# Moving the pooled-branch stores to the sync queue, with a rescheduled GLU-phase load sequence for y tiles, gate weights and GLU weights

A Trainium2 kernel in raw Bass, reviewed for correctness before it was run.

## The reference

~~~python
import math
import jax, jax.numpy as jnp
from jax import lax
import numpy as np
D_MODEL = 2048
BATCH = 1
SEQ = 1024
DEPTH = 1
CTX_LEN = 256
GRID_W = 64
MIX_WIDTH = D_MODEL
POOL_WIDTH = MIX_WIDTH // 2
SSM_WIDTH = MIX_WIDTH - POOL_WIDTH
POOL_WINDOWS = (2, 4, 8, 16)
POOL_GROUPS = len(POOL_WINDOWS)
POOL_GROUP_W = POOL_WIDTH // POOL_GROUPS
SSM_GROUP_CH = 16
SSM_GROUPS = SSM_WIDTH // SSM_GROUP_CH
SSM_STATE = 64
DT_MIN = 1e-3
DT_MAX = 1e-1
EPS = 1e-6
kernel_name = "hybrid_pool_s5_prefix_dit_block"
def _rmsnorm(v, g):
    v32 = v.astype(jnp.float32)
    out = v32 * lax.rsqrt(jnp.mean(v32 * v32, axis=-1, keepdims=True) + EPS)
    return (out * g.astype(jnp.float32)).astype(v.dtype)
def _centred_window_mean(v, window, axis):
    n = v.shape[axis]
    pad = [(0, 0)] * v.ndim
    pad[axis] = (1, 0)
    cs = jnp.pad(jnp.cumsum(v.astype(jnp.float32), axis=axis), pad)
    t = jnp.arange(n)
    lo = jnp.clip(t - window // 2, 0, n)
    hi = jnp.clip(t + window - window // 2, 0, n)
    s = jnp.take(cs, hi, axis=axis) - jnp.take(cs, lo, axis=axis)
    shape = [1] * v.ndim
    shape[axis] = n
    cnt = (hi - lo).astype(jnp.float32).reshape(shape)
    return (s / cnt).astype(v.dtype)
def _pool_mix(u, pool_w, pool_scale, axes):
    outs = []
    for g, w in enumerate(POOL_WINDOWS):
        ug = u[..., g * POOL_GROUP_W:(g + 1) * POOL_GROUP_W]
        m = ug
        for ax in axes:
            m = _centred_window_mean(m, w, ax)
        outs.append(jnp.einsum('...c,cd->...d', m - ug, pool_w[g]))
    return jnp.concatenate(outs, axis=-1) * pool_scale
def _linear_combine(left, right):
    a_l, b_l = left
    a_r, b_r = right
    return a_l * a_r, a_r * b_l + b_r
def _s5_scan(u, lam_re, lam_im, log_dt, b_re, b_im, h0, reverse):
    bsz, n = u.shape[0], u.shape[1]
    lam = lax.complex(lam_re.astype(jnp.float32), lam_im.astype(jnp.float32))
    dt = jnp.exp(log_dt.astype(jnp.float32))[:, None]
    a_bar = jnp.exp(lam * dt)
    b = lax.complex(b_re.astype(jnp.float32), b_im.astype(jnp.float32))
    b_bar = ((a_bar - 1.0) / lam)[..., None] * b
    ug = u.astype(jnp.float32).reshape(bsz, n, SSM_GROUPS, SSM_GROUP_CH)
    bu = lax.complex(jnp.einsum('blgh,gnh->blgn', ug, b_bar.real),
                     jnp.einsum('blgh,gnh->blgn', ug, b_bar.imag))
    first = n - 1 if reverse else 0
    bu = bu.at[:, first].add(a_bar * h0)
    a = jnp.broadcast_to(a_bar, bu.shape)
    _, hs = lax.associative_scan(_linear_combine, (a, bu), reverse=reverse, axis=1)
    return hs
def _s5_readout(hs, c_re, c_im):
    y = (jnp.einsum('blgn,ghn->blgh', hs.real, c_re.astype(jnp.float32))
         - jnp.einsum('blgn,ghn->blgh', hs.imag, c_im.astype(jnp.float32)))
    return y.reshape(hs.shape[0], hs.shape[1], SSM_WIDTH)
def _merge_branches(pool_out, u_ssm, hs_f, hs_b, z, c_re, c_im, d_skip, glu_w, glu_b, out_w):
    y = (_s5_readout(hs_f, c_re[0], c_im[0]) + _s5_readout(hs_b, c_re[1], c_im[1])).astype(u_ssm.dtype)
    y = jax.nn.gelu(y + d_skip * u_ssm)
    y1, y2 = jnp.split(y @ glu_w + glu_b, 2, axis=-1)
    ssm_out = y1 * jax.nn.sigmoid(y2)
    branch = jnp.concatenate([pool_out, ssm_out], axis=-1) * jax.nn.silu(z)
    return branch @ out_w
def _layer(x, ctx, c, c_ctx, ada_w, ada_b, norm_g, in_w, pool_w, pool_scale,
           lam_re, lam_im, log_dt, b_re, b_im, c_re, c_im, d_skip, glu_w, glu_b, out_w, update_ctx):
    bsz, seq = x.shape[0], x.shape[1]
    rows = seq // GRID_W
    shift, scale, gate = jnp.split(jax.nn.silu(c) @ ada_w + ada_b, 3, axis=-1)
    shift_c, scale_c, gate_c = jnp.split(jax.nn.silu(c_ctx) @ ada_w + ada_b, 3, axis=-1)
    h = _rmsnorm(x, norm_g) * (1.0 + scale[:, None]) + shift[:, None]
    hc = _rmsnorm(ctx, norm_g) * (1.0 + scale_c) + shift_c
    uc_ssm = hc @ in_w[:, POOL_WIDTH:MIX_WIDTH]
    zeros_h = jnp.zeros((bsz, SSM_GROUPS, SSM_STATE), jnp.complex64)
    hs_cf = _s5_scan(uc_ssm, lam_re[0], lam_im[0], log_dt[0], b_re[0], b_im[0], zeros_h, False)
    hs_cb = _s5_scan(uc_ssm, lam_re[1], lam_im[1], log_dt[1], b_re[1], b_im[1], zeros_h, True)
    if update_ctx:
        uc_pool = hc @ in_w[:, :POOL_WIDTH]
        zc = hc @ in_w[:, MIX_WIDTH:]
        pool_c = _pool_mix(uc_pool, pool_w, pool_scale, (1,))
        mix_c = _merge_branches(pool_c, uc_ssm, hs_cf, hs_cb, zc, c_re, c_im, d_skip, glu_w, glu_b, out_w)
        ctx = ctx + gate_c * mix_c
    proj = h @ in_w
    u_pool = proj[..., :POOL_WIDTH]
    u_ssm = proj[..., POOL_WIDTH:MIX_WIDTH]
    z = proj[..., MIX_WIDTH:]
    grid = u_pool.reshape(bsz, rows, GRID_W, POOL_WIDTH)
    pool_out = _pool_mix(grid, pool_w, pool_scale, (1, 2)).reshape(bsz, seq, POOL_WIDTH)
    hs_f = _s5_scan(u_ssm, lam_re[0], lam_im[0], log_dt[0], b_re[0], b_im[0], hs_cf[:, -1], False)
    hs_b = _s5_scan(u_ssm, lam_re[1], lam_im[1], log_dt[1], b_re[1], b_im[1], hs_cb[:, 0], True)
    mix = _merge_branches(pool_out, u_ssm, hs_f, hs_b, z, c_re, c_im, d_skip, glu_w, glu_b, out_w)
    x = x + gate[:, None] * mix
    return x, ctx
def setup_inputs(seed: int = 0) -> dict:
    key = jax.random.key(seed)
    k = jax.random.split(key, 24)
    nrm = jax.random.normal
    D, G, N, H = D_MODEL, SSM_GROUPS, SSM_STATE, SSM_GROUP_CH
    n_idx = jnp.arange(N, dtype=jnp.float32)
    return {
        "x": nrm(k[0], (BATCH, SEQ, D), jnp.float32),
        "c": nrm(k[1], (BATCH, D), jnp.float32),
        "ctx": nrm(k[2], (BATCH, CTX_LEN, D), jnp.float32),
        "c_ctx": nrm(k[3], (D,), jnp.float32),
        "ada_w": nrm(k[4], (DEPTH, D, 3 * D), jnp.float32) * (0.5 * D ** -0.5),
        "ada_b": 0.01 * nrm(k[5], (DEPTH, 3 * D), jnp.float32),
        "norm_g": 1.0 + 0.01 * nrm(k[6], (DEPTH, D), jnp.float32),
        "in_w": nrm(k[7], (DEPTH, D, 2 * MIX_WIDTH), jnp.float32) * D ** -0.5,
        "pool_w": nrm(k[8], (DEPTH, POOL_GROUPS, POOL_GROUP_W, POOL_GROUP_W), jnp.float32) * POOL_GROUP_W ** -0.5,
        "pool_scale": 1.0 + 0.1 * nrm(k[9], (DEPTH, POOL_WIDTH), jnp.float32),
        "s5_lam_re": -0.5 + 0.01 * nrm(k[10], (DEPTH, 2, G, N), jnp.float32),
        "s5_lam_im": jnp.pi * n_idx + 0.01 * nrm(k[11], (DEPTH, 2, G, N), jnp.float32),
        "s5_log_dt": jax.random.uniform(k[12], (DEPTH, 2, G), jnp.float32,
                                        minval=math.log(DT_MIN), maxval=math.log(DT_MAX)),
        "s5_b_re": nrm(k[13], (DEPTH, 2, G, N, H), jnp.float32) * (2 * H) ** -0.5,
        "s5_b_im": nrm(k[14], (DEPTH, 2, G, N, H), jnp.float32) * (2 * H) ** -0.5,
        "s5_c_re": nrm(k[15], (DEPTH, 2, G, H, N), jnp.float32) * N ** -0.5,
        "s5_c_im": nrm(k[16], (DEPTH, 2, G, H, N), jnp.float32) * N ** -0.5,
        "s5_d": nrm(k[17], (DEPTH, SSM_WIDTH), jnp.float32),
        "glu_w": nrm(k[18], (DEPTH, SSM_WIDTH, 2 * SSM_WIDTH), jnp.float32) * SSM_WIDTH ** -0.5,
        "glu_b": 0.01 * nrm(k[19], (DEPTH, 2 * SSM_WIDTH), jnp.float32),
        "out_w": nrm(k[20], (DEPTH, MIX_WIDTH, D), jnp.float32) * MIX_WIDTH ** -0.5,
        "final_g": 1.0 + 0.01 * nrm(k[21], (D,), jnp.float32),
    }
def reference(x, c, ctx, c_ctx, ada_w, ada_b, norm_g, in_w, pool_w, pool_scale,
              s5_lam_re, s5_lam_im, s5_log_dt, s5_b_re, s5_b_im, s5_c_re, s5_c_im, s5_d,
              glu_w, glu_b, out_w, final_g):
    for i in range(DEPTH):
        x, ctx = _layer(x, ctx, c, c_ctx, ada_w[i], ada_b[i], norm_g[i], in_w[i], pool_w[i], pool_scale[i],
                        s5_lam_re[i], s5_lam_im[i], s5_log_dt[i], s5_b_re[i], s5_b_im[i],
                        s5_c_re[i], s5_c_im[i], s5_d[i], glu_w[i], glu_b[i], out_w[i],
                        update_ctx=(i < DEPTH - 1))
    return _rmsnorm(x, final_g)
_drawn_inputs = setup_inputs
def setup_inputs(seed=0):
    import zlib
    import numpy as np
    out = dict(_drawn_inputs(seed))
    spreads = {}
    factors = {'ctx': 64.0,
     'c_ctx': 64.0,
     'ada_b': 8.0,
     'norm_g': 31.402,
     'pool_scale': 4.068,
     's5_lam_re': 64.0,
     's5_lam_im': 54.392,
     's5_log_dt': 64.0,
     's5_b_re': 64.0,
     's5_b_im': 64.0,
     's5_c_re': 64.0,
     's5_c_im': 64.0,
     'glu_b': 64.0,
     'final_g': 29.898}
    for name, (base, spread) in spreads.items():
        noise = np.random.default_rng([zlib.crc32(name.encode()), seed]).standard_normal(out[name].shape)
        drawn = base * np.exp(spread * noise) if base else spread * noise
        out[name] = __import__('jax').numpy.asarray(drawn.astype(out[name].dtype))
    for name, factor in factors.items():
        out[name] = (out[name] * factor).astype(out[name].dtype)
    return out
~~~

## The kernel before

This version passed the check below.

Parts that the change does not touch are left out, as marked.

~~~python
import math
from contextlib import ExitStack
import numpy as np
import concourse.bass as bass
from concourse import mybir
D = 2048
T = 1024
TC = 256
GW = 64
GR = T // GW
PW = D // 2
SW = D // 2
WINDOWS = (2, 4, 8, 16)
PGW = PW // len(WINDOWS)
SG, SH, SN = 64, 16, 64
KT = D // 128
L = 8
CX, CC = T // L, TC // L
SEQC = CX + CC
XC = SEQC + CC
GQ = 4
NQ = SG // GQ
EPS = 1e-6
NB = 512
LANES = 2 * L - 1
JP = L + 2
V_C, V_CC, V_ADAB, V_NG, V_GLUB, V_PS, V_END = 0, 16, 32, 80, 96, 112, 120
def hybrid_block(nc, x, c, ctx_in, c_ctx, ada_w, ada_b, norm_g, in_w, pool_w, pool_scale,
# ... lines 29 to 31 left out
    ALU = mybir.AluOpType
    ACT = mybir.ActivationFunctionType
    ds = bass.ds
    es = ExitStack()
    with es:
        def sem(name):
            return es.enter_context(nc.semaphore(name))
        def scratch(name, shape):
            kind = "ExternalOutput" if debug else "Internal"
            return nc.dram_tensor(name, shape, f32, kind=kind).ap()
# ... lines 42 to 44 left out
        up_scr = scratch("up_scr", [PW, T])
        pb_scr = scratch("pb_scr", [PW, T])
        yo_scr = scratch("yo_scr", [T, D])
        p_scr = scratch("p_scr", [NQ, 2, L, 2, GQ, SN])
        b_scr = scratch("b_scr", [NQ, 2, SH, 2, GQ, SN])
        ctab = scratch("ctab", [128, SG, 3, SH])
        qtab = scratch("qtab", [128, SG, 2, JP])
        btab = scratch("btab", [128, SG, 2, SH])
        BASE = 16512
        HI, LO, RAW = BASE, BASE + 65536, BASE + 131072
        WHI, WLO = RAW + 8192, RAW + 16384
        SMALL = RAW + 24576
        WK = SMALL + 2528
# ... lines 58 to 94 left out
        SA, SB = HI + 49152, RAW
# ... lines 96 to 114 left out
        WORK_BYTES = 46464
# ... lines 116 to 123 left out
        X = work("X", [128, GQ, XC])
        PT = work("PT", [128, 2, GQ * SN])
        BT = work("BT", [128, 2, GQ * SN])
        H = work("H", [128, GQ, 2, CX])
        M = work("M", [128, GQ, L * SH])
        CQ = work("CQ", [128, GQ, 3, SH])
        QQ = work("QQ", [128, GQ, 2, JP])
        BZ = work("BZ", [128, 2, GQ, 2, SH])
        E = work("E", [128, 2, 2, GQ * SN])
        TG = work("TG", [128, 2, 256])
        F = work("F", [128, GQ, 2, JP, SH])
        yst = at("yst", [128, GQ, CX], w_[0])
        strip = work("strip", [SH, GQ, LANES, SH])
        R = work("R", [128, GQ, 2, SEQC])
        TV = work("TV", [128, 2, GQ * JP * SH])
        G = work("G", [128, GQ, 2, SEQC])
        y_in = [at(f"y_in{s}", [128, T], WK + (3072, 15424)[s]) for s in range(2)]
        gate_buf = [at(f"gate_buf{s}", [128, D], HI + 32768 + 8192 * s) for s in range(4)]
        sg = at("sg", [128, T], WK + 12288)
        z_in = at("z_in", [128, T], WK + 4096)
        bf = at("bf", [128, T], WK)
        zp_in = [at(f"zp_in{s}", [128, T], WK + (8192, 45056)[s]) for s in range(2)]
        up_in = [at(f"up_in{s}", [128, 2, T], (WK + 16384, LO + 57344)[s]) for s in range(2)]
        inv_in = at("inv_in", [128, T], WK + 24576)
        PA = at("PA", [128, 2048], WK + 28672)
        PB = at("PB", [128, 2048], WK + 36864)
# ... lines 150 to 159 left out
        S = {}
        def sm(name):
            if name not in S:
                S[name] = es.enter_context(nc.semaphore(name))
            return S[name]
        START = {"bank_free0": 1, "bank_free1": 1, "strip_evicted": 1, "s_read": 1, "y_evicted": 1, "pool_evicted": 1,
                 "zst_stored0": 16, "zst_stored1": 16, "zst_stored2": 16, "zst_stored3": 16, "y_done": 1, "yst_stored": 16, "hs_ready": 1,
                 "s_done": 1, "y_ready": 1, "y_added": 1, "skipped": 1}
        def past(name, n):
            return sm(name), n + START[name]
        ps = es.enter_context(nc.psum_tensor("ps", [128, 8, NB], f32))
        block = es.enter_context(nc.Block())
        PROJ = 12
        T_SSM, T_Z, T_POOL, T_GLU, T_OUT, T_END = 0, 16, 48, 64, 80, 112
        G_SSM, G_Z, G_POOL, G_GLU = 0, 4, 12, 16
        OUT_ORDER = (4, 5, 6, 0, 1, 2, 3, 7)
# ... lines 176 to 182 left out
        def _(sp):
# ... lines 184 to 187 left out
            def apart(semaphore, value):
                sp.wait_ge(semaphore, value)
                sp.sem_inc(sm("sp_passed"), 1)
            def ada_load(k, piece, s, buf=ada_buf):
                sp.dma_start(buf[s][:, :].unsqueeze(1), ada_rows[:, ds(k, 1), piece * D:(piece + 1) * D]) \
                    .then_inc(sm(f"ada_loaded{s}"), 16)
            for s in range(4):
                ada_load(s // 2, s % 2, s)
            with sp.Fori(1, 8) as i:
                for s in range(4):
                    apart(sm("ada_used"), i * 4 + (s - 3))
                    ada_load(i * 2 + s // 2, s % 2, s)
            def raw_free(t):
                apart(sm("w_lo_ready"), t - 1)
# ... lines 202 to 204 left out
            for j in range(4):
# ... lines 206 to 209 left out
                in_tile(PW, j, j % 2)
            with sp.Fori(1, 4) as i:
                for j in range(4):
                    raw_free(i * 4 + (T_SSM + j))
# ... lines 214 to 242 left out
                                 strip[:, :, L - 1 - t_:2 * L - 1 - t_, :].rearrange("p g a b -> p g (a b)")).then_inc(sm("m_loaded"), 16)
            def store_y(q):
                for g in range(GQ):
                    sp.dma_start(y_q[ds(q, 1), :, :, g, :].rearrange("o t h c -> (o t) h c"), yst[:, g, :]) \
                        .then_inc(sm("yst_stored"), 16)
            sp.sem_inc(sm("yst_stored"), START["yst_stored"])
            for j in range(3):
                proj_tile(0, j)
            sp.wait_ge(sm("w_used"), T_Z)
            sp.wait_ge(sm("u_stored"), 16 * 4)
            sp.wait_ge(sm("p_stored"), 16 * 24)
            load_powers(0, 0)
            load_u(0)
            load_c(0)
            sp.wait_ge(sm("e_ready"), 1)
            load_powers(0, 1)
            sp.wait_ge(sm("bz_zeroed"), 1)
            load_b(0)
            def proj_block(i, last):
                for j in range(PROJ):
                    a, r = divmod(j, 3)
                    q = i * 4 + a
                    more = not last or a < 3
                    if r == 2:
                        apart(*past("strip_evicted", q + 1))
                        lay_taps(q)
                    if not last or j < 9:
                        proj_tile(i, j + 3)
                    elif j == 9:
                        glu_tile_pair(0)
                    if last and j == PROJ - 1:
                        sp.wait_ge(sm("w_used"), T_GLU - 1)
                        for s in range(2):
                            ada_load(s, 2, s, gate_buf)
                        sp.wait_ge(sm("e_ready"), 2 * NQ)
                        sp.wait_ge(*past("s_done", NQ))
                        for k in range(2):
                            sp.dma_start(y_in[k][:, :], y_scr.rearrange("(k p) t c -> k p (t c)", p=128)[k]).then_inc(sm(f"y_loaded{k}"), 16)
                    if r == 0 and more:
                        apart(sm("e_ready"), q * 2 + 2)
                        load_powers(q + 1, 0)
                    if r == 1 and more:
                        apart(sm("e_ready"), q * 2 + 3)
                        load_powers(q + 1, 1)
                        apart(sm("f_ready"), q + 1)
                        load_c(q + 1)
                    if r == 2:
                        if more:
                            load_b(q + 1)
                            apart(*past("skipped", q + 1))
                            load_u(q + 1)
                        if last and a == 3:
                            sp.wait_ge(sm("w_used"), T_GLU)
                            for n in (2, 3):
                                ada_load(n, 2, n, gate_buf)
                        apart(*past("y_evicted", q + 1))
                        store_y(q)
            def glu_tile_pair(i):
                for h, col in enumerate((SW, 0)):
                    raw_free(i * 2 + (T_GLU + h))
                    sp.dma_start(w_raw[h][:, :].rearrange("p (b n) -> p b n", b=8),
                                 glu_tiles[:, :, ds(i * 128 + col, 128)]).then_inc(sm(f"w_loaded{h}"), 16)
            with sp.Fori(0, 3) as i:
                proj_block(i, False)
            proj_block(3, True)
            y_rows = y_scr.rearrange("(k p) t c -> k p (t c)", p=128)
            def load_y(k):
                sp.dma_start(y_in[k % 2][:, :], y_rows[k]).then_inc(sm(f"y_loaded{k % 2}"), 16)
            sp.wait_ge(*past("yst_stored", NQ * 64))
            for k in range(2, 8):
                sp.wait_ge(*past("y_ready", k - 1))
                load_y(k)
                sp.wait_ge(sm("ada_used"), 32 + k - 1)
                ada_load(k + 2, 2, (k + 2) % 4, gate_buf)
            for n in range(10, 16):
                sp.wait_ge(sm("ada_used"), 32 + n - 3)
                ada_load(n, 2, n % 4, gate_buf)
            with sp.Fori(1, 8) as i:
                glu_tile_pair(i)
            with sp.Fori(0, 4) as i:
                for j, a in enumerate(OUT_ORDER):
                    raw_free(i * 8 + (T_OUT + j))
                    sp.dma_start(w_raw[j % 2][:, :].rearrange("p (b n) -> p b n", b=2),
                                 out_tiles[:, a, :, ds(i * NB, NB)]).then_inc(sm(f"w_loaded{j % 2}"), 16)
            for tok in range(8):
                sp.wait_ge(sm("out_a_ready" if tok % 2 == 0 else "out_v_ready"), tok // 2 + 1)
                sp.dma_start(out[0, 128 * tok:128 * (tok + 1), 0:3 * NB], yfin[tok // 4][:, tok % 4, :]).then_inc(sm("stored"), 16)
                sp.wait_ge(sm("out_b_ready"), tok + 1)
                sp.dma_start(out[0, 128 * tok:128 * (tok + 1), 3 * NB:], yb[:, tok, :]).then_inc(sm("stored"), 16)
            sp.wait_ge(sm("stored"), 16 * 16)
        @block.tensor
        def _(pe):
            pe.sem_inc(sm("y_done"), START["y_done"])
            pe.sem_inc(sm("s_done"), START["s_done"])
            def x_transposes(i, s):
                pe.wait_ge(sm("xn_ready"), i + 1)
                for kb in range(4):
                    b = kb % 2
                    n = 2 * i + kb // 2
                    if n > 0:
                        pe.wait_ge(sm(f"tr_evicted{b}"), n)
                    for r in range(4):
                        k = 4 * kb + r
                        mm = pe.transpose(ps[:, 2 + b, 128 * r:128 * (r + 1)], x_tile[s][:, 128 * k:128 * (k + 1)], ident[:, :])
                    mm.then_inc(sm(f"tr_done{b}"), 1)
            def ada_matmuls(n, k, piece, s, first, last):
                pe.wait_ge(sm(f"ada_loaded{s}"), 16 * (n // 4 + 1))
                for q in range(4):
                    mm = pe.matmul(ps[32 * q:32 * q + 2, piece, :], cs[:, k, :], ada_buf[s][:, NB * q:NB * (q + 1)],
                                   start=first, stop=last)
                mm.then_inc(sm("ada_used"), 1)
            pe.wait_ge(sm("ident_ready"), 2)
            pe.wait_ge(sm("vecs_loaded"), 16 * len(vec_src))
            pe.transpose(ps[:, 7, 0:V_END], vecs[:, :], ident[0:V_END, 0:V_END]).then_inc(sm("vT_done"), 1)
            pe.wait_ge(sm("d_rep_ready"), 1)
            pe.transpose(ps[:, 6, 0:SG], d_rep[:, :, :].rearrange("g t h -> g (t h)"), ident[0:SG, 0:SG]).then_inc(sm("vT_done"), 1)
            pe.wait_ge(sm("cs_ready"), 1)
            for n in range(32):
                ada_matmuls(n, n // 2, n % 2, n % 4, n < 2, n >= 30)
                if n % 2 == 1 and n // 2 < 10:
                    x_transposes(n // 2, (n // 2) % 2)
                if n == 21:
                    pe.wait_ge(sm("pw_ready"), 1)
                    blocks = [pw_[:, j, ri, :] for j in range(L + 1) for ri in range(2)]
                    blocks += [b_bar[:, h, ri, :] for h in range(SH) for ri in range(2)]
                    blocks += [pp[w][:, :] for w in ("wr", "wi", "r8")]
                    rounds = [blocks[0:8], blocks[8:16], blocks[16:18]] + [blocks[18 + 8 * r:26 + 8 * r] for r in range(4)] + [blocks[50:53]]
                    for r, blk in enumerate(rounds):
                        if r > 0:
                            pe.wait_ge(sm("pf_evicted"), r)
                            pe.wait_ge(sm("pbk_evicted"), r)
                        for i_, src in enumerate(blk):
                            for d_ in range(2):
# ... lines 376 to 406 left out
            def in_tile(t, s, j, g, ctx):
# ... lines 408 to 426 left out
                mm.then_inc(sm("w_used"), 1)
            with pe.Fori(0, 4) as i:
                for j in range(4):
                    in_tile(i * 4 + (T_SSM + j), j % 2, j, i + G_SSM, True)
# ... lines 431 to 462 left out
            pe.wait_ge(*past("bank_free1", G_Z))
            with pe.Fori(0, 4) as i:
                for j in range(PROJ):
                    in_tile(i * PROJ + (T_Z + j), j % 2, j % 4, i * 3 + (G_Z + j // 4), False)
                    (ssm_states, ssm_strips, ssm_readout)[j % 3](i * 4 + j // 3)
            def pool_matmuls(g):
                up = up_in[(g + 1) % 2]
                pe.wait_ge(sm("diff_ready"), g * 2 + 2)
                pe.wait_ge(sm("pw_loaded"), g * 16 + 16)
                pe.wait_ge(*past("pool_evicted", g))
                for mo in range(2):
                    for n in range(2):
# ... lines 475 to 478 left out
            def gate_matmuls(n):
                pe.wait_ge(sm(f"ada_loaded{n % 4}"), 16 * (8 + n // 4 + 1))
                for q in range(4):
                    mm = pe.matmul(ps[32 * q:32 * q + 1, 7, :], cs[:, n, 0:1], gate_buf[n % 4][:, NB * q:NB * (q + 1)],
                                   start=n == 0, stop=n == 15)
                mm.then_inc(sm("ada_used"), 1)
            def glu_group(i, first=False):
                for h in range(2):
                    pe.wait_ge(sm("w_lo_ready"), i * 2 + (T_GLU + h + 1))
                    pe.wait_ge(*past(f"bank_free{1 - h}", i + G_GLU))
                    for k in range(8):
# ... lines 490 to 497 left out
                        if first:
                            gate_matmuls(8 * h + k)
            pe.wait_ge(*past("s_read", NQ))
            glu_group(0, True)
            pe.wait_ge(*past("skipped", NQ))
            pe.wait_ge(sm("gate_row_ready"), 1)
            pool_matmuls(0)
            glu_group(1)
            pool_matmuls(1)
            for g, first, end in ((2, 2, 5), (3, 5, 7)):
                with pe.Fori(first, end) as i:
                    glu_group(i)
                pool_matmuls(g)
            glu_group(7)
            pe.wait_ge(*past("pool_evicted", 4))
            pe.wait_ge(sm("ones_ready"), 1)
            for q in range(4):
                mm = pe.matmul(ps[:, 4 + q, :], ones[32 * q:32 * q + 1, :], gate_row[32 * q:32 * q + 1, :], start=True, stop=True)
            mm.then_inc(sm("gate_done"), 1)
            with pe.Fori(0, 4) as i:
                for j, a_ in enumerate(OUT_ORDER):
                    pe.wait_ge(sm("w_lo_ready"), i * 8 + (T_OUT + j + 1))
# ... lines 520 to 540 left out
        def _(act):
# ... lines 542 to 573 left out
            for s in range(2):
                x_evict(s, cT, 128 * s)
                x_norm(2 + s, s, 8 + 4 * s, 32)
            with act.Fori(0, 3) as i:
                for s in range(2):
                    x_evict(i * 2 + (2 + s), xT, i * 256 + 128 * s)
# ... lines 580 to 612 left out
            act.dma_start(ctab, c_st[:, :, :, :]).then_inc(sm("params_stored"), 16)
            act.wait_ge(sm("ada_used"), 32)
            for q in range(4):
                e_ = act.activation(ada_row[32 * q:32 * q + 2, :, :], ps[32 * q:32 * q + 2, 0:2, :], ACT.Copy)
            e_.then_inc(sm("ada_row_ready"), 1)
            def h_split(ks):
                with act.Fori(*ks) as k:
                    act.wait_ge(sm("h_scaled"), k + 1)
                    act.activation(act_hi[:, ds(k, 1), :], xT[:, ds(k, 1), :], ACT.Copy).then_inc(sm("h_hi_ready"), 1)
# ... lines 622 to 650 left out
            u_evict(0)
            with act.Fori(1, 4) as i:
                tiles(T_SSM, 4, i, (1, 2, 3, 4))
                u_evict(i)
# ... lines 655 to 672 left out
            def taps(q):
                act.wait_ge(sm("strip_done"), q + 1)
                act.wait_ge(*past("yst_stored", q * 64))
                act.activation(strip[:, :, :, :].rearrange("p (b g) a c -> p b (g a c)", b=2),
                               ps[0:SH, 4:6, 0:2 * LANES * SH], ACT.Copy).then_inc(sm("strip_evicted"), 1)
            def readout(q):
                act.wait_ge(*past("skipped", q + 1))
                act.activation(yst[:, :, :].rearrange("p g c -> p (g c)"), yst[:, :, :].rearrange("p g c -> p (g c)"),
                               ACT.Gelu_apprx_tanh).then_inc(sm("y_evicted"), 1)
            with act.Fori(0, 4) as i:
                for j in range(PROJ):
                    q = i * 4 + j // 3
# ... lines 685 to 691 left out
            act.wait_ge(sm("w_used"), T_GLU)
            with act.Fori(0, 4) as i:
                for s in range(2):
                    act.wait_ge(sm(f"y_loaded{s}"), i * 16 + 16)
# ... lines 696 to 720 left out
            branch_hi(0, True)
            with act.Fori(1, 7) as i:
                glu_group(i)
                branch_hi(i, True)
# ... lines 725 to 743 left out
            square_sums(0, 0)
            with act.Fori(1, 3) as i:
                tiles(T_OUT, 8, i, range(1, 9))
                square_sums(i, i * 8)
# ... lines 748 to 754 left out
        def _(dve):
            dve.sem_inc(sm("s_read"), START["s_read"])
            dve.sem_inc(sm("pool_evicted"), START["pool_evicted"])
            dve.sem_inc(sm("hs_ready"), START["hs_ready"])
            dve.sem_inc(sm("y_ready"), START["y_ready"])
# ... lines 760 to 766 left out
            class repeat:
                def __init__(self, lo, hi, per):
                    self.lo, self.hi, self.per, self.f = lo, hi, per, dve.Fori(lo, hi)
                def __enter__(self):
                    i = self.f.__enter__()
# ... lines 772 to 780 left out
            TT, TS, STT = dve.tensor_tensor, dve.tensor_scalar, dve.scalar_tensor_tensor
# ... lines 782 to 806 left out
            for s in range(2):
                x_scale(s, s)
                x_evict(s, cT, 128 * s)
            with repeat(1, 5, 2 * 12) as i:
                for s in range(2):
                    x_scale(i * 2 + s, s)
                    x_evict(i * 2 + s, xT, i * 256 + (128 * s - 256))
            P = {n_: t[:, :] for n_, t in pp.items()}
            def exp(dst, x_, n_, r_, p_, bits):
                MAGIC = 12582912.0
# ... lines 817 to 826 left out
            def reduce_angle(dst, x_, n_):
                MAGIC = 12582912.0
# ... lines 829 to 929 left out
            def h_split(lo_, hi_):
                with dve.Fori(lo_, hi_) as k:
                    TS(xT[:, ds(k, 1), :], xT[:, ds(k, 1), :], gmul[:, ds(k, 1), 0], modT[:, 0, ds(k, 1), 0],
                       ALU.mult, ALU.add).then_inc(sm("h_scaled"), 1)
# ... lines 934 to 951 left out
            dve.sem_inc(sm("tabs_free"), 1)
            with dve.Fori(1, 4) as i:
                tiles(T_SSM, 4, i, (1, 2, 3, 4))
            dve.wait_ge(sm("w_used"), T_Z)
# ... lines 956 to 1002 left out
            def skip(q):
# ... lines 1004 to 1008 left out
                e_.then_inc(sm("skipped"), 1)
            with repeat(0, 4, 4 * (6 + 9 + 6)) as i:
                for j in range(PROJ):
                    if j % 3 == 2:
                        states(i * 4 + j // 3)
                    tiles(T_Z, PROJ, i, (j + 1,))
                    (c_powers, recurrence, skip)[j % 3](i * 4 + j // 3)
            with dve.Fori(0, 4) as i:
                for s in range(2):
                    dve.wait_ge(sm("y_hi_ready"), i * 2 + s + 1)
                    TT(act_lo[:, ds(i * 2 + s, 1), :], y_in[s][:, :].unsqueeze(1), act_hi[:, ds(i * 2 + s, 1), :].bitcast(f32),
                       ALU.subtract).then_inc(sm("y_ready"), 1)
            def glu_group(i):
# ... lines 1022 to 1029 left out
                if isinstance(i, int) and i == 0:
                    dve.wait_ge(sm("gbias_loaded"), 16)
                    dve.wait_ge(sm("ada_used"), 48)
                    for q in range(4):
                        rows = slice(32 * q, 32 * q + 1)
# ... lines 1035 to 1046 left out
            def pool_evict(g):
                dve.wait_ge(sm("pool_done"), g * 2 + 2)
                dve.wait_ge(sm("zp_loaded"), g * 32 + 32)
                for mo in range(2):
                    for n in range(2):
                        e_ = STT(up_in[(g + 1) % 2][:, mo, NB * n:NB * (n + 1)], ps[:, 4 + 2 * mo + n, :], vT[:, ds(g * 2 + (V_PS + mo), 1)],
                                 zp_in[mo][:, NB * n:NB * (n + 1)], ALU.mult, ALU.mult)
                e_.then_inc(sm("pool_evicted"), 1)
            glu_group(0)
            pool_evict(0)
            glu_group(1)
            pool_evict(1)
            for g, first, end in ((2, 2, 5), (3, 5, 7)):
                if g == 3:
                    dve.wait_ge(sm("bp_stored"), 48)
                with dve.Fori(first, end) as i:
                    glu_group(i)
                pool_evict(g)
# ... lines 1065 to 1096 left out
            out_evict(0)
            with dve.Fori(1, 3) as i:
                tiles(T_OUT, 8, i, range(1, 9))
                out_evict(i)
# ... lines 1101 to 1127 left out
        def _(gp):
            TT = gp.tensor_tensor
# ... lines 1130 to 1134 left out
            class repeat:
                def __init__(self, lo, hi, per):
                    self.lo, self.hi, self.per, self.f = lo, hi, per, gp.Fori(lo, hi)
                def __enter__(self):
                    i = self.f.__enter__()
# ... lines 1140 to 1153 left out
            for s in range(2):
                gp.dma_start(x_tile[s][:, :], ctx_in[0, 128 * s:128 * (s + 1), :]).then_inc(sm(f"xt_loaded{s}"), 16)
            with gp.Fori(0, 4) as i:
                for s in range(2):
                    gp.wait_ge(sm("tr_done0"), i * 4 + 2 * s + 2)
# ... lines 1159 to 1167 left out
                for g in range(GQ):
                    rows = slice(64 * d_ + g, 64 * d_ + 64, GQ)
                    src = pw_[rows, 0:L, :, :] if d_ == 1 else pw_[rows, L - 1::-1, :, :]
                    for ri in range(2):
                        gp.dma_start(p_scr[:, d_, :, ri, g, :], src[:, :, ri, :]).then_inc(sm("p_stored"), 16)
                    gp.dma_start(b_scr[:, d_, :, :, g, :].rearrange("q h ri n -> q (h ri) n"),
                                 b_bar[rows, :, :, :].rearrange("p h ri n -> p (h ri) n")).then_inc(sm("p_stored"), 16)
            gp.wait_ge(sm("p_stored"), 16 * 24)
            gp.wait_ge(sm("pt_done"), 8)
            for ri, c_ in enumerate((c_re, c_im)):
                for d_ in range(2):
                    gp.dma_start(c_nat[:, :, ri, d_, :], c_[0, d_].rearrange("(oc g) h n -> (g h) oc n", g=8)).then_inc(sm("c_loaded"), 16)
            gp.wait_ge(sm("w_used"), T_Z)
            gp.wait_ge(sm("u_stored"), 16 * 4)
            gp.wait_ge(sm("bz_zeroed"), 1)
            link(gp.memset(R[:, :, 0, 0], 1.0))
            link(gp.memset(R[:, :, 1, 0], 0.0))
            spans = [(0, 1, 1), (0, 2, 2), (0, 4, 4), (0, 8, 8), (0, 16, 16), (0, 32, 32), (0, 64, 32), (32, 64, 32),
                     (0, 128, SEQC - 1 - 128)]
            with repeat(0, NQ, 16 + 1 + 4 * len(spans)) as q:
                for d_ in range(2):
                    gp.wait_ge(sm("ptab_loaded"), q * 64 + 32 * (d_ + 1))
                    if d_ == 0:
                        gp.wait_ge(*past("s_done", q))
                    for half in range(2):
                        cols = slice(2 * SN * half, 2 * SN * (half + 1))
                        t0, t1 = (TG[:, i_, :].rearrange("p (ri f) -> p ri f", ri=2) for i_ in range(2))
                        link(TT(t0, BT[:, :, cols], PT[:, 0:1, cols].broadcast_to([128, 2, 2 * SN]), ALU.mult))
                        link(TT(t1, BT[:, :, cols], PT[:, 1:2, cols].broadcast_to([128, 2, 2 * SN]), ALU.mult))
                        link(TT(E[:, d_, 0, cols], t0[:, 0, :], t1[:, 1, :], ALU.subtract))
                        link(TT(E[:, d_, 1, cols], t0[:, 1, :], t1[:, 0, :], ALU.add))
                    gp.sem_inc(sm("e_ready"), 1)
                gp.wait_ge(*past("hs_ready", q))
                link(gp.tensor_copy(R[:, :, :, 1], wT[:, 0:2, ds(q * GQ, GQ)].rearrange("p w g -> p g w")))
                for s0, m, n in spans:
                    src = R[:, :, :, s0 + 1:s0 + n + 1]
                    t0, t1 = (TG[:, i_, 0:GQ * 2 * n].rearrange("p (g ri n) -> p g ri n", g=GQ, ri=2) for i_ in range(2))
                    link(TT(t0, src, R[:, :, 0:1, m:m + 1].broadcast_to([128, GQ, 2, n]), ALU.mult))
                    link(TT(t1, src, R[:, :, 1:2, m:m + 1].broadcast_to([128, GQ, 2, n]), ALU.mult))
                    o_ = slice(m + s0 + 1, m + s0 + 1 + n)
                    link(TT(R[:, :, 0, o_], t0[:, :, 0, :], t1[:, :, 1, :], ALU.subtract))
                    link(TT(R[:, :, 1, o_], t0[:, :, 1, :], t1[:, :, 0, :], ALU.add))
                gp.sem_inc(sm("r_ready"), 1)
            z_rows = z_scr.rearrange("(k p) t -> k p t", p=128)
            up_rows = up_scr.rearrange("(g m p) t -> g p m t", m=2, p=128)
            gp.wait_ge(*past("hs_ready", NQ))
            gp.wait_ge(*past("y_done", NQ))
            gp.wait_ge(*past("yst_stored", NQ * 64))
            gp.wait_ge(sm("w_used"), T_GLU)
            for n in range(4):
                gp.wait_ge(*past(f"zst_stored{n}", 16 * 12))
            gp.memset(ones[:, :], 1.0).then_inc(sm("ones_ready"), 1)
            gp.dma_start(gate_row[0:128:32, :], ada_b[0:1, 2 * D:3 * D].rearrange("o (q n) -> (o q) n", q=4)).then_inc(sm("gbias_loaded"), 16)
            def store_branch(g):
                gp.wait_ge(*past("pool_evicted", g + 1))
                gp.dma_start(pb_scr.rearrange("(g m p) t -> g p m t", m=2, p=128)[g], up_in[(g + 1) % 2][:, :, :]).then_inc(sm("bp_stored"), 16)
            for g, w in enumerate(WINDOWS):
                up = up_in[(g + 1) % 2]
                if g >= 2:
                    store_branch(g - 2)
                    gp.wait_ge(sm("bp_stored"), 16 * (g - 1))
                gp.dma_start(up[:, :, :], up_rows[g]).then_inc(sm("up_loaded"), 16)
                gp.dma_start(inv_in[:, :], inv_count[g:g + 1, :].to_broadcast([128, T])).then_inc(sm("up_loaded"), 16)
                gp.wait_ge(sm("up_loaded"), 32 * (g + 1))
                for m in range(2):
                    half = w // 2
                    rows = GR + w
                    cur, oth = PA, PB
                    x3 = up[:, m, :].rearrange("p (r c) -> p r c", c=GW)
                    d_, n = 1, rows
                    cols = GW + w
                    while d_ < w:
                        n -= d_
                        lastlevel = 2 * d_ == w
                        if d_ == 1:
                            n_out = GR if lastlevel else n
                            width = cols if lastlevel else GW
                            o3 = oth[:, 0:n_out * width].rearrange("p (r c) -> p r c", c=width)
                            if lastlevel:
                                gp.memset(o3[:, :, 0:half], 0.0)
                                gp.memset(o3[:, :, half + GW:], 0.0)
                                o3 = o3[:, :, half:half + GW]
                            if half > 1:
                                gp.memset(o3[:, 0:half - 1, :], 0.0)
                            gp.tensor_copy(o3[:, half - 1, :], x3[:, 0, :])
                            if half + GR - 1 < n_out:
                                gp.tensor_copy(o3[:, half + GR - 1, :], x3[:, GR - 1, :])
                            if half + GR < n_out:
                                gp.memset(o3[:, half + GR:, :], 0.0)
                            link(TT(o3[:, half:half + GR - 1, :], x3[:, 0:GR - 1, :], x3[:, 1:GR, :], ALU.add))
                        elif lastlevel:
                            pad = oth[:, 0:GR * cols].rearrange("p (r c) -> p r c", c=cols)
                            gp.memset(pad[:, :, 0:half], 0.0)
                            gp.memset(pad[:, :, half + GW:], 0.0)
                            c3 = cur[:, :].rearrange("p (r c) -> p r c", c=GW)
                            link(TT(pad[:, :, half:half + GW], c3[:, 0:GR, :], c3[:, d_:d_ + GR, :], ALU.add))
                        else:
                            link(TT(oth[:, 0:n * GW], cur[:, 0:n * GW], cur[:, d_ * GW:(d_ + n) * GW], ALU.add))
                        cur, oth = oth, cur
                        d_ *= 2
                    d_, n = 1, cols
                    cv = cur[:, 0:GR * cols].rearrange("p (r c) -> p r c", c=cols)
                    while d_ < w:
                        n = GW if 2 * d_ == w else n - d_
                        ov = oth[:, 0:GR * n].rearrange("p (r c) -> p r c", c=n)
                        link(TT(ov, cv[:, :, 0:n], cv[:, :, d_:d_ + n], ALU.add))
                        cur, oth = oth, cur
                        cv = ov
                        d_ *= 2
                    link(TT(cur[:, 0:T], cur[:, 0:T], inv_in[:, :], ALU.mult))
                    link(TT(up[:, m, :], cur[:, 0:T], up[:, m, :], ALU.subtract))
                    gp.sem_inc(sm("diff_ready"), 1)
                if g == 0:
                    gp.wait_ge(*past("y_ready", 8))
                else:
                    gp.wait_ge(*past("pool_evicted", g))
                gp.dma_start(pw_in[:, :, :], pool_w[0, g].rearrange("(k p) n -> p k n", p=128)).then_inc(sm("pw_loaded"), 16)
                for mo in range(2):
                    gp.dma_start(zp_in[mo][:, :], z_rows[2 * g + mo]).then_inc(sm("zp_loaded"), 16)
            store_branch(2)
            store_branch(3)
            gp.wait_ge(sm("bp_stored"), 16 * 4)
            for k in range(8):
                if k >= 2:
                    gp.wait_ge(sm("pbr_ready"), k - 1)
                gp.dma_start(pb_in[k % 2][:, :], pb_scr[128 * k:128 * (k + 1), :]).then_inc(sm(f"pb_loaded{k % 2}"), 16)
            gp.dma_start(fg_bc[:, :], final_g.unsqueeze(0).to_broadcast([128, D])).then_inc(sm("fg_loaded"), 16)
            gp.wait_ge(sm("pbr_ready"), 8)
            x_v = x[0].rearrange("(a p) n -> p a n", p=128)
            yo_v = yo_scr.rearrange("(a p) n -> p a n", p=128)
            with gp.Fori(0, 3) as i:
                apart(*past("y_added", i * 8))
                gp.dma_start(xb[:, :, :], x_v[:, :, ds(i * NB, NB)]).then_inc(sm("xb_loaded"), 16)
                apart(*past("y_added", i * 8 + 8))
                gp.dma_start(yo_v[:, :, ds(i * NB, NB)], yb[:, :, :]).then_inc(sm("yb_stored"), 16)
            apart(*past("y_added", 24))
            gp.dma_start(xb[:, :, :], x_v[:, :, 3 * NB:]).then_inc(sm("xb_loaded"), 16)
            gp.wait_ge(sm("yb_stored"), 48)
            gp.wait_ge(sm("w_used"), T_END - 5)
            for tok in range(8):
                gp.dma_start(yfin[tok // 4][:, tok % 4, :], yo_v[:, tok, 0:3 * NB]).then_inc(sm(f"yfin_loaded{tok}"), 16)
_INS = ["x", "c", "ctx", "c_ctx", "ada_w", "ada_b", "norm_g", "in_w", "pool_w", "pool_scale", "s5_lam_re", "s5_lam_im",
        "s5_log_dt", "s5_b_re", "s5_b_im", "s5_c_re", "s5_c_im", "s5_d", "glu_w", "glu_b", "out_w", "final_g"]
_OUTS = [((1, T, D), "float32")]
def _inv_counts():
    def counts(n, w):
        t = np.arange(n)
        return np.clip(t + w - w // 2, 0, n) - np.clip(t - w // 2, 0, n)
    return np.stack([(1.0 / np.outer(counts(GR, w), counts(GW, w))).reshape(T) for w in WINDOWS]).astype(np.float32)
def kernel(**inputs):
    import numpy as _np
    import concourse.bacc as _bacc
    from concourse import mybir as _mybir
    from concourse.bass_utils import run_bass_kernel_spmd as _run
    nc = _bacc.Bacc("TRN2", target_bir_lowering=False, num_devices=1)
    arrays, args = {}, []
    for name in _INS:
        a = _np.ascontiguousarray(inputs[name])
        arrays[f"in_{name}_dram"] = a
        args.append(nc.dram_tensor(f"in_{name}_dram", a.shape, _mybir.dt.from_np(a.dtype), kind="ExternalInput").ap())
    a = _inv_counts()
    arrays["inv_count_dram"] = a
    args.append(nc.dram_tensor("inv_count_dram", a.shape, _mybir.dt.from_np(a.dtype), kind="ExternalInput").ap())
    for i, (shape, dtype) in enumerate(_OUTS):
        dt = _mybir.dt.from_np(_np.dtype(dtype))
        args.append(nc.dram_tensor(f"out_{i}_dram", shape, dt, kind="ExternalOutput").ap())
    hybrid_block(nc, *args)
    r = _run(nc, [arrays], core_ids=[0])
    return r.results[0]["out_0_dram"]
~~~

## The change

The change takes the four `store_branch` transfers off the GpSimd queue. It issues them from the sync queue between the GLU weight loads, each at a point where its pooled result should already be evicted. The y reload for k = 2..6 now waits only for the first 14 SSM groups' stores, and only k = 7 waits for all 16. The gate weights are prefetched one tile less deeply, so each y load comes earlier in the queue.

~~~diff
--- before.py
+++ after.py
@@ -292,10 +292,9 @@
                             apart(*past("skipped", q + 1))
                             load_u(q + 1)
                         if last and a == 3:
                             sp.wait_ge(sm("w_used"), T_GLU)
-                            for n in (2, 3):
-                                ada_load(n, 2, n, gate_buf)
+                            ada_load(2, 2, 2, gate_buf)
                         apart(*past("y_evicted", q + 1))
                         store_y(q)
             def glu_tile_pair(i):
                 for h, col in enumerate((SW, 0)):
@@ -307,19 +306,32 @@
             proj_block(3, True)
             y_rows = y_scr.rearrange("(k p) t c -> k p (t c)", p=128)
             def load_y(k):
                 sp.dma_start(y_in[k % 2][:, :], y_rows[k]).then_inc(sm(f"y_loaded{k % 2}"), 16)
-            sp.wait_ge(*past("yst_stored", NQ * 64))
+            sp.wait_ge(*past("yst_stored", (NQ - 2) * 64))
             for k in range(2, 8):
+                if k == 7:
+                    sp.wait_ge(*past("yst_stored", NQ * 64))
                 sp.wait_ge(*past("y_ready", k - 1))
                 load_y(k)
-                sp.wait_ge(sm("ada_used"), 32 + k - 1)
-                ada_load(k + 2, 2, (k + 2) % 4, gate_buf)
-            for n in range(10, 16):
+                sp.wait_ge(sm("ada_used"), 32 + k - 2)
+                ada_load(k + 1, 2, (k + 1) % 4, gate_buf)
+            for n in range(9, 16):
                 sp.wait_ge(sm("ada_used"), 32 + n - 3)
                 ada_load(n, 2, n % 4, gate_buf)
-            with sp.Fori(1, 8) as i:
+            def store_branch(g):
+                sp.wait_ge(*past("pool_evicted", g + 1))
+                sp.dma_start(pb_scr.rearrange("(g m p) t -> g p m t", m=2, p=128)[g], up_in[(g + 1) % 2][:, :, :]).then_inc(sm("bp_stored"), 16)
+            glu_tile_pair(1)
+            glu_tile_pair(2)
+            store_branch(0)
+            glu_tile_pair(3)
+            store_branch(1)
+            with sp.Fori(4, 7) as i:
                 glu_tile_pair(i)
+            store_branch(2)
+            glu_tile_pair(7)
+            store_branch(3)
             with sp.Fori(0, 4) as i:
                 for j, a in enumerate(OUT_ORDER):
                     raw_free(i * 8 + (T_OUT + j))
                     sp.dma_start(w_raw[j % 2][:, :].rearrange("p (b n) -> p b n", b=2),
@@ -1217,15 +1229,11 @@
             for n in range(4):
                 gp.wait_ge(*past(f"zst_stored{n}", 16 * 12))
             gp.memset(ones[:, :], 1.0).then_inc(sm("ones_ready"), 1)
             gp.dma_start(gate_row[0:128:32, :], ada_b[0:1, 2 * D:3 * D].rearrange("o (q n) -> (o q) n", q=4)).then_inc(sm("gbias_loaded"), 16)
-            def store_branch(g):
-                gp.wait_ge(*past("pool_evicted", g + 1))
-                gp.dma_start(pb_scr.rearrange("(g m p) t -> g p m t", m=2, p=128)[g], up_in[(g + 1) % 2][:, :, :]).then_inc(sm("bp_stored"), 16)
             for g, w in enumerate(WINDOWS):
                 up = up_in[(g + 1) % 2]
                 if g >= 2:
-                    store_branch(g - 2)
                     gp.wait_ge(sm("bp_stored"), 16 * (g - 1))
                 gp.dma_start(up[:, :, :], up_rows[g]).then_inc(sm("up_loaded"), 16)
                 gp.dma_start(inv_in[:, :], inv_count[g:g + 1, :].to_broadcast([128, T])).then_inc(sm("up_loaded"), 16)
                 gp.wait_ge(sm("up_loaded"), 32 * (g + 1))
@@ -1283,10 +1291,8 @@
                     gp.wait_ge(*past("pool_evicted", g))
                 gp.dma_start(pw_in[:, :, :], pool_w[0, g].rearrange("(k p) n -> p k n", p=128)).then_inc(sm("pw_loaded"), 16)
                 for mo in range(2):
                     gp.dma_start(zp_in[mo][:, :], z_rows[2 * g + mo]).then_inc(sm("zp_loaded"), 16)
-            store_branch(2)
-            store_branch(3)
             gp.wait_ge(sm("bp_stored"), 16 * 4)
             for k in range(8):
                 if k >= 2:
                     gp.wait_ge(sm("pbr_ready"), k - 1)
~~~

## The check

The check is the build for the chip, then a run in the instruction-level simulator with its race detector on. The run must end, and the outputs must be finite and agree with the reference within bounds. The ways it can end:

A. it passes
B. a data race: two accesses to the same memory (SBUF, PSUM or DRAM) that nothing orders, a PSUM bank conflict among them
C. a semaphore race: a wait that different increments can meet, or an increment or clear that is not ordered with a wait and can change what the wait sees
D. deadlock or hang: instructions wait on each other for ever, whether the build finds the cycle, the simulator stops, or the run times out
E. NaN or inf turns up in an output or on the way
F. wrong values: finite, but they differ from the reference by more than the check allows
G. a read of memory that was never written or still holds another tile's data, or an access out of bounds
H. the build refuses the kernel: no space, an operand or instruction that the hardware rules do not allow, or a check of the builder such as low-precision accumulation
I. the chip stops the program with an error

## The review, before the run

**y reload.** `y_rows[k]` covers channel groups 2k and 2k+1, so k = 2..6 needs groups 4..13. The new wait is `(NQ - 2) * 64`, and k = 7 waits for `NQ * 64`. The lower count is unambiguous. `store_y(q)` follows `y_evicted` q+1, which comes from ACT's `readout(q)`. `taps(q)` has by then waited for `yst_stored` q*64. When SP reaches the wait, 15 groups have already landed. Safe.

**Gate weights.** Loads n = 0, 1, 2 are issued in the last projection block, n = k+1 for k = 2..7 gives 3..8, and the final loop gives 9..15. Each n appears once. Buffer n%4 was last used by n-4, so reuse needs `ada_used` ≥ 32+n-3. With n = k+1 that is 32+k-2, as written. PE needs `y_ready`, `w_lo_ready`, `bank_free` and earlier gate tiles to get there, and there is no cycle here. The `ada_loaded{s}` order is unchanged. Safe.

**Store contents and addresses.** The source is still `up_in[(g + 1) % 2]` after `pool_evicted` g+1, and the `pb_scr` rows are the same. GpSimd reads `pb_scr` only after `bp_stored` reaches 64. Shapes, dtypes and numerics are untouched.

**bp_stored counts.** There are four increments of 16. GpSimd waits for 16 at g = 2, 32 at g = 3, and 64 at the end. Previously GpSimd waited right after issuing stores 0 and 1. Now SP can issue store 1 without store 0 having completed, and nothing orders GpSimd's wait for 16 before it. The Trainium skill's DMA page warns that two DMAs in flight on one semaphore can meet such a wait with mixed increments. In time they are a whole GLU group apart, so store 0 should land first. A strict ordering check could still object.

**SP order against DVE's wait for 48.** This place deserves the least trust. DVE runs `if g == 3: dve.wait_ge(sm("bp_stored"), 48)` before GLU groups 5 and 6, so it needs stores 0, 1 and 2. SP now issues `store_branch(2)` only after `with sp.Fori(4, 7)`, which means after `glu_tile_pair(6)`.

- Pair 6 loads tiles 76 and 77.
- `raw_free(t)` waits for `w_lo_ready` ≥ t-1.
- Tile 77 therefore needs 76, meaning tile 75 must be split.
- Tile 75 is T_GLU + 2*5 + 1, the second weight tile of GLU group 5.

The hidden part of DVE's `glu_group` matters, but the neighbouring phases show how far ahead splitting runs. The projection loop uses `tiles(T_Z, PROJ, i, (j + 1,))` and ends with tile 64. The output loop starts its range at T_OUT + 1. DVE does no other split between the projection loop and `glu_group(0)`. So group i splits 64+2i+1 and 64+2i+2.

Group 4 ends with tile 74, leaving `w_lo_ready` at 75. DVE then does `pool_evict(2)` and stops at `bp_stored` 48. SP passes the wait for tile 76 (75 is enough), issues that load, and blocks on 76 for tile 77. Tile 75 is split only in `glu_group(5)`, behind the wait. The cycle is:

- DVE waits for store 2.
- Store 2 sits behind tile 77 in SP's program order.
- Tile 77 waits for DVE to split tile 75.

In the old version GpSimd issued store 2 independently of SP's tile stream, so no cycle existed.

**Other placements.** Store 0 follows pair 2, which needs tile 67 from group 1. Store 1 follows pair 3, which needs tile 69 from group 2. DVE does not wait on either before those splits. Store 3 follows pair 7, which needs tile 77 from group 6, and DVE needs no further `bp_stored` value there. Only store 2 closes a loop.

The main alternatives are the semaphore complaint on `bp_stored` arriving first, or a hidden split that runs two tiles ahead.

A 0.06, B 0.04, C 0.24, D 0.62, E 0.01, F 0.01, G 0.01, H 0.01, I 0.00

Forecast: D.

## The result

The version failed with a semaphore race.

~~~text
SemaphoreRace: SP (I-1104) increments semaphore 132:bp_stored from 16 to 32 and is not ordered after Pool (I-7508)'s wait for it >= 16, which can be met by SP (I-1096) (incremented it to 16) and also by this update: on hardware the wait may pass after either.
~~~

## The repair

A later version passed the same check. Against the failing version:

~~~diff
--- before.py
+++ after.py
@@ -314,28 +314,29 @@
                 sp.wait_ge(*past("y_ready", k - 1))
                 load_y(k)
                 sp.wait_ge(sm("ada_used"), 32 + k - 2)
                 ada_load(k + 1, 2, (k + 1) % 4, gate_buf)
             for n in range(9, 16):
                 sp.wait_ge(sm("ada_used"), 32 + n - 3)
                 ada_load(n, 2, n % 4, gate_buf)
             def store_branch(g):
                 sp.wait_ge(*past("pool_evicted", g + 1))
-                sp.dma_start(pb_scr.rearrange("(g m p) t -> g p m t", m=2, p=128)[g], up_in[(g + 1) % 2][:, :, :]).then_inc(sm("bp_stored"), 16)
+                sp.dma_start(pb_scr.rearrange("(g m p) t -> g p m t", m=2, p=128)[g], up_in[(g + 1) % 2][:, :, :]).then_inc(sm(f"bp_stored{(g + 1) % 2}"), 16)
             glu_tile_pair(1)
             glu_tile_pair(2)
             store_branch(0)
             glu_tile_pair(3)
             store_branch(1)
-            with sp.Fori(4, 7) as i:
+            with sp.Fori(4, 6) as i:
                 glu_tile_pair(i)
             store_branch(2)
-            glu_tile_pair(7)
+            with sp.Fori(6, 8) as i:
+                glu_tile_pair(i)
             store_branch(3)
             with sp.Fori(0, 4) as i:
                 for j, a in enumerate(OUT_ORDER):
                     raw_free(i * 8 + (T_OUT + j))
                     sp.dma_start(w_raw[j % 2][:, :].rearrange("p (b n) -> p b n", b=2),
                                  out_tiles[:, a, :, ds(i * NB, NB)]).then_inc(sm(f"w_loaded{j % 2}"), 16)
             for tok in range(8):
                 sp.wait_ge(sm("out_a_ready" if tok % 2 == 0 else "out_v_ready"), tok // 2 + 1)
                 sp.dma_start(out[0, 128 * tok:128 * (tok + 1), 0:3 * NB], yfin[tok // 4][:, tok % 4, :]).then_inc(sm("stored"), 16)
@@ -1064,19 +1065,19 @@
                         e_ = STT(up_in[(g + 1) % 2][:, mo, NB * n:NB * (n + 1)], ps[:, 4 + 2 * mo + n, :], vT[:, ds(g * 2 + (V_PS + mo), 1)],
                                  zp_in[mo][:, NB * n:NB * (n + 1)], ALU.mult, ALU.mult)
                 e_.then_inc(sm("pool_evicted"), 1)
             glu_group(0)
             pool_evict(0)
             glu_group(1)
             pool_evict(1)
             for g, first, end in ((2, 2, 5), (3, 5, 7)):
                 if g == 3:
-                    dve.wait_ge(sm("bp_stored"), 48)
+                    dve.wait_ge(sm("bp_stored1"), 32)
                 with dve.Fori(first, end) as i:
                     glu_group(i)
                 pool_evict(g)
             glu_group(7)
             dve.wait_ge(sm("gate_bc_ready"), 1)
             dve.sem_inc(sm("out_free"), 4)
             tiles(T_OUT, 8, 0, (1,))
             for k in range(8):
                 dve.wait_ge(sm("pbr_hi_ready"), k + 1)
@@ -1227,19 +1228,19 @@
             gp.wait_ge(*past("yst_stored", NQ * 64))
             gp.wait_ge(sm("w_used"), T_GLU)
             for n in range(4):
                 gp.wait_ge(*past(f"zst_stored{n}", 16 * 12))
             gp.memset(ones[:, :], 1.0).then_inc(sm("ones_ready"), 1)
             gp.dma_start(gate_row[0:128:32, :], ada_b[0:1, 2 * D:3 * D].rearrange("o (q n) -> (o q) n", q=4)).then_inc(sm("gbias_loaded"), 16)
             for g, w in enumerate(WINDOWS):
                 up = up_in[(g + 1) % 2]
                 if g >= 2:
-                    gp.wait_ge(sm("bp_stored"), 16 * (g - 1))
+                    gp.wait_ge(sm(f"bp_stored{(g + 1) % 2}"), 16)
                 gp.dma_start(up[:, :, :], up_rows[g]).then_inc(sm("up_loaded"), 16)
                 gp.dma_start(inv_in[:, :], inv_count[g:g + 1, :].to_broadcast([128, T])).then_inc(sm("up_loaded"), 16)
                 gp.wait_ge(sm("up_loaded"), 32 * (g + 1))
                 for m in range(2):
                     half = w // 2
                     rows = GR + w
                     cur, oth = PA, PB
                     x3 = up[:, m, :].rearrange("p (r c) -> p r c", c=GW)
                     d_, n = 1, rows
@@ -1286,19 +1287,20 @@
                     link(TT(up[:, m, :], cur[:, 0:T], up[:, m, :], ALU.subtract))
                     gp.sem_inc(sm("diff_ready"), 1)
                 if g == 0:
                     gp.wait_ge(*past("y_ready", 8))
                 else:
                     gp.wait_ge(*past("pool_evicted", g))
                 gp.dma_start(pw_in[:, :, :], pool_w[0, g].rearrange("(k p) n -> p k n", p=128)).then_inc(sm("pw_loaded"), 16)
                 for mo in range(2):
                     gp.dma_start(zp_in[mo][:, :], z_rows[2 * g + mo]).then_inc(sm("zp_loaded"), 16)
-            gp.wait_ge(sm("bp_stored"), 16 * 4)
+            gp.wait_ge(sm("bp_stored0"), 32)
+            gp.wait_ge(sm("bp_stored1"), 32)
             for k in range(8):
                 if k >= 2:
                     gp.wait_ge(sm("pbr_ready"), k - 1)
                 gp.dma_start(pb_in[k % 2][:, :], pb_scr[128 * k:128 * (k + 1), :]).then_inc(sm(f"pb_loaded{k % 2}"), 16)
             gp.dma_start(fg_bc[:, :], final_g.unsqueeze(0).to_broadcast([128, D])).then_inc(sm("fg_loaded"), 16)
             gp.wait_ge(sm("pbr_ready"), 8)
             x_v = x[0].rearrange("(a p) n -> p a n", p=128)
             yo_v = yo_scr.rearrange("(a p) n -> p a n", p=128)
             with gp.Fori(0, 3) as i:
~~~

## Which parts matter

Each of these was run through the same check:

- only the part of the repair at lines 323 to 323 (from `sp.dma_start(pb_scr.rearrange("(g m p) t -> g p m t", m=2, p=128)[g], `) of the failing version: deadlocked ("DeadlockException: Deadlock detected! / simulate(): machine quiescent with 5 timeline(s) still parked — deadlock: /   core 0 I-1126: parked on SemWait { wait: SyncWait { sync_type: semaphore, id: 111, ant_name: Some("w_lo_ready"), wait_mode: sem_ge_reg, wait_value: None, wait_reg: Some("SP_tmp_1123") }, receive_overhead_ns: 0 }")
- only the part of the repair at lines 1236 to 1236 (from `gp.wait_ge(sm("bp_stored"), 16 * (g - 1))`) of the failing version: deadlocked ("DeadlockException: Deadlock detected! / simulate(): machine quiescent with 5 timeline(s) still parked — deadlock: /   core 0 I-1126: parked on SemWait { wait: SyncWait { sync_type: semaphore, id: 111, ant_name: Some("w_lo_ready"), wait_mode: sem_ge_reg, wait_value: None, wait_reg: Some("SP_tmp_1123") }, receive_overhead_ns: 0 }")
- the repair without its part at lines 323 to 323 (from `sp.dma_start(pb_scr.rearrange("(g m p) t -> g p m t", m=2, p=128)[g], `) of the failing version: deadlocked ("DeadlockException: Deadlock detected! / simulate(): machine quiescent with 5 timeline(s) still parked — deadlock: /   core 0 I-1133: parked on SemWait { wait: SyncWait { sync_type: semaphore, id: 131, ant_name: Some("pool_evicted"), wait_mode: sem_ge_imm, wait_value: Some(4), wait_reg: None }, receive_overhead_ns: 0 }")
- the repair without its part at lines 329 to 332 (from `with sp.Fori(4, 7) as i:`) of the failing version: deadlocked ("DeadlockException: Deadlock detected! / simulate(): machine quiescent with 5 timeline(s) still parked — deadlock: /   core 0 I-1126: parked on SemWait { wait: SyncWait { sync_type: semaphore, id: 111, ant_name: Some("w_lo_ready"), wait_mode: sem_ge_reg, wait_value: None, wait_reg: Some("SP_tmp_1123") }, receive_overhead_ns: 0 }")
- the repair without its part at lines 1073 to 1073 (from `dve.wait_ge(sm("bp_stored"), 48)`) of the failing version: deadlocked ("DeadlockException: Deadlock detected! / simulate(): machine quiescent with 5 timeline(s) still parked — deadlock: /   core 0 I-1155: parked on SemWait { wait: SyncWait { sync_type: semaphore, id: 111, ant_name: Some("w_lo_ready"), wait_mode: sem_ge_reg, wait_value: None, wait_reg: Some("SP_tmp_1152") }, receive_overhead_ns: 0 }")
- the repair without its part at lines 1236 to 1236 (from `gp.wait_ge(sm("bp_stored"), 16 * (g - 1))`) of the failing version: deadlocked ("DeadlockException: Deadlock detected! / simulate(): machine quiescent with 5 timeline(s) still parked — deadlock: /   core 0 I-1133: parked on SemWait { wait: SyncWait { sync_type: semaphore, id: 131, ant_name: Some("pool_evicted"), wait_mode: sem_ge_imm, wait_value: Some(4), wait_reg: None }, receive_overhead_ns: 0 }")

## Why

**The fault.** All four `store_branch` transfers raise one semaphore, `bp_stored`, by 16 each. The change moved them from GpSimd to SP and left their consumers unchanged. GpSimd still waits `gp.wait_ge(sm("bp_stored"), 16 * (g - 1))`, which is 16 at g = 2 and 32 at g = 3.

Before the change, GpSimd issued store 0, waited for 16, and issued store 1 a whole pooling step later. Program order on one engine put the second increment behind the wait.

After the change, SP issues store 0 and then store 1, held only by `sp.wait_ge(*past("pool_evicted", g + 1))` and the weight loads. Store 1 needs DVE's `pool_evict(1)`. That needs GpSimd's `zp_in` loads for g = 1, which stand just before the g = 2 wait in GpSimd's order. Nothing in the printed code that SP waits on before store 1 depends on GpSimd work after that wait.

So store 1 can raise the count from 16 to 32 while GpSimd has not yet passed its wait for 16. The message says this: I-1096 brings the count to 16 and I-1104 to 32. They are the first and second increments, hence stores 0 and 1. The only wait for 16 is the one at g = 2.

No chain puts store 2 behind the wait for 32 at g = 3 either, but this alone does not show a race there. Of GpSimd's work, store 2 needs nothing later than the `zp_in` loads of g = 2, which precede that wait. The run stopped before reaching it, and the second fault below would keep store 2 from being issued in this order, so this is not run.

**What cures the race.** The repair gives each `up_in` buffer its own semaphore, `bp_stored{(g + 1) % 2}`. Stores 0 and 2 raise `bp_stored1`; stores 1 and 3 raise `bp_stored0`.

The second raise of each is now ordered behind the wait for 16. Store 2 needs `pool_evict(2)`, which needs PE's `pool_matmuls(2)`, which waits for `diff_ready` 6. GpSimd raises `diff_ready` to 6 only after its g = 2 wait. Store 3 follows the g = 3 wait in the same way, through `diff_ready` 8. This is real ordering, not a silenced check.

The store line and the GpSimd wait do this together. The DVE wait and the two final waits for 32 are renamings that must follow.

**A second fault behind it.** The repair without its part at 329 to 332 has consistent semaphore names, yet it deadlocks with SP parked on `w_lo_ready`. In code order:

- SP issues `store_branch(2)` after `Fori(4, 7)`. Pair 6's second tile, 77, comes before that store and needs `w_lo_ready` ≥ 76.
- DVE runs `pool_evict(2)`, then waits for store 2, then runs `glu_group(5)`.
- By the review's count, group 4 leaves `w_lo_ready` at 75, and group 5 supplies 76.

SP therefore waits for DVE's later split, while DVE waits for SP's later store. Ending the loop at 6 puts store 2 after pair 5, whose tile 75 needs only 74.

**What the other runs show.** The remaining deadlocks come from mixed old and new semaphore names, where some wait names a semaphore that nobody raises. They show that the renamings belong together and say little about either fault. In two of them SP parks on `pool_evicted` with value 4, which is `store_branch(2)`'s wait.

**What has nothing to do with it.** The earlier y reload and the shallower gate prefetch stay in the passing version.

**Not settled.** The split helper `tiles` is left out, so the count of 75 is inferred, though the deadlock run agrees with it. The two final waits were not run as a separate part. The failing version with the race detector off was not run.

## On a chip

The Trainium skill's DMA page says that two transfers in flight on one semaphore can satisfy a wait before the first has landed. GpSimd could then reload `up_in[1]` with `up_rows[2]` while store 0 still reads it, spoiling group 0 of `pb_scr`; this needs store 0 to be unfinished when store 1 starts, and no run shows that. The second fault would hang a chip whenever it is reached, which rests on the code's wait order and the simulator's deadlock in the run without the repair's part at 329 to 332.

## The review in hindsight

The review named the cause of the reported failure but chose another letter. Under **bp_stored counts** it wrote that SP can issue store 1 without store 0 having completed, that "nothing orders GpSimd's wait for 16 before it", and cited the page on shared semaphores.

It then set this aside: "In time they are a whole GLU group apart, so store 0 should land first. A strict ordering check could still object." That weighs likely timing. The detector asks whether an ordering exists, and the review had just said that none does. Tracing `store_branch(1)` back through `pool_evicted` to GpSimd's g = 1 `zp_in` loads would have confirmed that the chain ends just before the wait.

The question was also how the version fails first. Store 1 follows pair 3 in SP's order, well before tile 77, so with the detector on the race is reported before the deadlock can be reached. The review also did not apply the same test to the wait for 32.

Its deadlock argument was sound. The cycle of store 2, tile 77 and DVE's wait for store 2 (48 on `bp_stored` here, 32 on `bp_stored1` in the repair) fits the deadlock of the run without the repair's part at 329 to 332, and `Fori(4, 6)` removes it. The prediction was right about the second fault and wrong about which comes first.

## What to carry to other kernels

When transfers move from the engine that waits on them to another engine, the program order that separated their increments is lost. For every wait below the final count, look for a chain from that wait, or from all the increments it counts, to the next increment of the same semaphore, and treat a mere gap in time as no order. One semaphore per reused buffer can restore the chain, where the buffer's next store depends on work the waiter does after its wait; check that it does. Also place each moved store in its new queue and check that nothing ahead of it there depends on work its consumer does only after the store; two such faults can sit in one change, and the earlier one can hide the later.
